# A change to a kernel

A Trainium2 kernel in Tile for eight cores. Each change is traced through the code before it is run; then its result is given, and at the end why.

## The inputs

From the reference program:

~~~python
D_MODEL = 1024
BATCH = 1
SEQ = 1024
DEPTH = 2
DEC_BATCH = 1
DEC_SEQ = 1024
PAST_LEN = 128
N_GROUPS = 4
GROUP_W = D_MODEL // N_GROUPS
HEAD_DIM = 64
CONV_A_W = 3
MLA_HEADS = GROUP_W // HEAD_DIM
MLA_NOPE = 64
MLA_ROPE = 32
MLA_V = GROUP_W // MLA_HEADS
MLA_Q_RANK = 3 * D_MODEL // 16
MLA_KV_RANK = D_MODEL // 8
ROPE_THETA = 10000.0
CONV_C_W = 31
SWA_HEADS = GROUP_W // HEAD_DIM
SWA_KV_HEADS = 2
SWA_G = SWA_HEADS // SWA_KV_HEADS
WINDOW = 128
BLOCK = 128
N_BUCKETS = 32
MAX_DIST = 128
EPS = 1e-6
NEG = -1e30
IN_SIZES = (
    GROUP_W, GROUP_W, GROUP_W, GROUP_W,
    MLA_Q_RANK, MLA_KV_RANK, MLA_ROPE, GROUP_W,
    GROUP_W, GROUP_W, GROUP_W,
    SWA_HEADS * HEAD_DIM, SWA_KV_HEADS * HEAD_DIM,
    SWA_KV_HEADS * HEAD_DIM, GROUP_W,
)
IN_WIDTH = sum(IN_SIZES)
kernel_name = "hybrid_parallel_group_encoder"
_drawn_inputs = setup_float32
def setup_float32(seed: int = 0) -> dict:
    key = jax.random.key(0)
    ks = jax.random.split(key, 20)
    f = jnp.float32
    nrm = lambda k, shape, sc: jax.random.normal(k, shape, f) * sc
    return {
        "x_prompt": jax.random.normal(ks[0], (BATCH, SEQ, D_MODEL), f),
        "x_sample": jax.random.normal(ks[1], (DEC_BATCH, DEC_SEQ, D_MODEL), f),
        "g_pre": 1.0 + nrm(ks[2], (DEPTH, D_MODEL), 0.01),
        "g_post": 1.0 + nrm(ks[3], (DEPTH, D_MODEL), 0.01),
        "w_in": nrm(ks[4], (DEPTH, D_MODEL, IN_WIDTH), D_MODEL ** -0.5),
        "w_out": nrm(ks[5], (DEPTH, N_GROUPS * GROUP_W, D_MODEL), (N_GROUPS * GROUP_W) ** -0.5),
        "conv_a_w": nrm(ks[6], (DEPTH, CONV_A_W, GROUP_W), CONV_A_W ** -0.5),
        "conv_a_b": nrm(ks[7], (DEPTH, GROUP_W), 0.01),
        "mla_g_q": 1.0 + nrm(ks[8], (DEPTH, MLA_Q_RANK), 0.01),
        "mla_w_q_up": nrm(ks[9], (DEPTH, MLA_Q_RANK, MLA_HEADS * (MLA_NOPE + MLA_ROPE)), MLA_Q_RANK ** -0.5),
        "mla_g_kv": 1.0 + nrm(ks[10], (DEPTH, MLA_KV_RANK), 0.01),
        "mla_w_kv_up": nrm(ks[11], (DEPTH, MLA_KV_RANK, MLA_HEADS * (MLA_NOPE + MLA_V)), MLA_KV_RANK ** -0.5),
        "conf_w_dw": nrm(ks[12], (DEPTH, CONV_C_W, GROUP_W), CONV_C_W ** -0.5),
        "conf_b_dw": nrm(ks[13], (DEPTH, GROUP_W), 0.01),
        "conf_ln_g": 1.0 + nrm(ks[14], (DEPTH, GROUP_W), 0.01),
        "conf_ln_b": nrm(ks[15], (DEPTH, GROUP_W), 0.01),
        "conf_w_pw": nrm(ks[16], (DEPTH, GROUP_W, GROUP_W), GROUP_W ** -0.5),
        "swa_sink": nrm(ks[17], (DEPTH, SWA_HEADS), 0.5),
        "rel_bias": nrm(ks[18], (N_BUCKETS, SWA_HEADS), 0.5),
    }
def setup_float32(seed=0):
    import zlib
    import numpy as np
    out = dict(_drawn_inputs(seed))
    spreads = {}
    factors = {'g_post': 5.161,
     'conv_a_b': 5.527,
     'mla_g_q': 8.0,
     'mla_g_kv': 8.0,
     'conf_b_dw': 4.748,
     'conf_ln_g': 7.963,
     'conf_ln_b': 8.0,
     'swa_sink': 64.0}
    for name, (base, spread) in spreads.items():
        noise = np.random.default_rng([zlib.crc32(name.encode()), seed]).standard_normal(out[name].shape)
        drawn = base * np.exp(spread * noise) if base else spread * noise
        out[name] = __import__('jax').numpy.asarray(drawn.astype(out[name].dtype))
    for name, factor in factors.items():
        out[name] = (out[name] * factor).astype(out[name].dtype)
    return out
def setup_inputs():
    return {k: jnp.asarray(v).astype(jnp.bfloat16) for k, v in setup_float32(0).items()}
~~~

## The kernel

This version passes the check below. Parts that the changes do not touch are left out, as marked.

~~~python
import math
import numpy as np
import ml_dtypes
import concourse.bass as bass
from concourse import mybir
from concourse.replica_groups import get_cc_xor_peer_info
dt = mybir.dt
F32, F32R, F16, BF16, I32 = dt.float32, dt.float32r, dt.float16, dt.bfloat16, dt.int32
AF = mybir.ActivationFunctionType
OP = mybir.AluOpType
AX = mybir.AxisListType
GROUPS = [list(range(8))]
D = 1024
NK = 8
EPS = 1e-6
NEG = -1e30
QS = 96.0 ** -0.5
AB, AC, AH, AG = 0, 256, 512, 768
BQ, BG = 1024, 1376
CVA, CVB, CG = 1632, 1888, 2144
DQ, DK, DV, DG = 2400, 2656, 2784, 2912
R_DW, R_DWB, R_LNG, R_LNB, R_CAW, R_CAB = 0, 62, 64, 66, 68, 74
WARM = 84
M_LO, M_KT, M_V, M_UE, M_AE, M_SZ = 256, 512, 768, 1024, 1084, 1088
def input_shard_spec():
    rows = ("core_b", "hbm")
    return {"x_prompt": (None, rows, None), "x_sample": (None, rows, None)}
def _t5_buckets(rel):
    half, max_exact = 16, 8
    n = np.abs(rel)
    large = max_exact + (np.log(np.maximum(n, 1) / max_exact) / math.log(128 / max_exact) * (half - max_exact)).astype(np.int32)
    large = np.minimum(large, half - 1)
    return (rel > 0).astype(np.int32) * half + np.where(n < max_exact, n, large).astype(np.int32)
def _tables():
    inv = (10000.0 ** (-np.arange(0, 32, 2, dtype=np.float32) / 32)).astype(np.float32)
    ang = np.arange(1024, dtype=np.float32)[:, None] * inv[None, :]
    cos, sin = np.cos(ang).astype(np.float32), np.sin(ang).astype(np.float32)
    qt = np.zeros((4, 128, 2, 256), np.float32)
    kt = np.zeros((4, 128, 2, 2, 32), np.float32)
    for b in range(4):
        r = slice(b * 256, b * 256 + 256)
        c2 = np.concatenate([cos[r], cos[r]], 1).T
        s2 = np.concatenate([sin[r], sin[r]], 1).T
        qt[b, :, 0] = np.tile(c2, (4, 1)) * QS
        qt[b, :, 1] = np.tile(s2, (4, 1)) * QS
        for t in range(2):
            rr = slice(b * 256 + t * 128, b * 256 + t * 128 + 128)
            kt[b, :, t, 0] = np.concatenate([cos[rr], cos[rr]], 1)
            kt[b, :, t, 1] = np.concatenate([-sin[rr], sin[rr]], 1)
    mask = np.zeros((8, 128, 4), np.float32)
    for c in range(8):
        left, right = c % 4 != 0, c % 4 != 3
        mask[c, :, 0] = float(left)
        mask[c, :, 1] = float(right)
        mask[c, :, 2] = 0.0 if left else NEG
        mask[c, :, 3] = 0.0 if right else NEG
    rel = np.arange(512) - 255
    oh = np.zeros((33, 512), np.float32)
    oh[_t5_buckets(rel), np.arange(512)] = 1.0
    oh[32] = np.where(np.abs(rel) <= 128, 0.0, NEG)
    ident = np.eye(128, dtype=np.float32)
    return qt, kt, mask, oh.astype(ml_dtypes.bfloat16), ident, ident[::-1].copy().astype(ml_dtypes.bfloat16)
def kernel(tc, ins, outs):
    nc = tc.nc
    V, S, G, T, SP = nc.vector, nc.scalar, nc.gpsimd, nc.tensor, nc.sync
    NOSYNC = mybir.DependencyInfo(mybir.DependencyClass.NoSync, mybir.DependencyReason.DATA)
    first = {}
    def mm(out, lhsT, rhs, bank, start=False, stop=False):
        key = id(bank)
        is_first = key not in first
        i = T.matmul(out, lhsT, rhs, start=is_first, stop=stop, skip_group_check=True)
        if is_first:
            first[key] = (i, bank)
        else:
            tc.add_manual_dep(i.ins, first[key][0].ins.name, NOSYNC, reason="bank start")
        return i
    qt_np, kt_np, mask_np, oh_np, id_np, anti_np = _tables()
    qt_d = nc.inline_tensor(qt_np, name="tqt")
# ... lines 79 to 83 left out
    btab = nc.dram_tensor("btab", [4, 512], BF16)
    spid = SP.partition_id()
    gpid = G.partition_id()
    apid = S.partition_id()
    vpid = V.partition_id()
    stream = vpid // 4
    astream = apid // 4
    base = stream * 4
    sbase = (spid // 4) * 4
    left = (vpid + 7) % 8
    right = (vpid + 1) % 8
    with tc.sbuf_pool(name="c", bufs=1) as cp, tc.sbuf_pool(name="w", bufs=1) as wp, \
            tc.sbuf_pool(name="r", bufs=2) as rp, tc.psum_pool(name="ps", bufs=3) as pp:
        def bank(tag="p"):
            return pp.tile([128, 512], F32, name="b" + tag, tag=tag, bufs={"p": 3, "s": 3, "o": 2}[tag])
        wcols = {}
        def load_w(l, name, lo, n, eng):
            if n == 256:
                t = wp.tile([128, NK, n], BF16, name="wcol", tag="wcol", bufs=5)
            else:
                t = wp.tile([128, NK, n], BF16, name="w_" + name)
            eng.dma_start(t[:], ins["w_in"][l, :, lo:lo + n].rearrange("(k p) n -> p k n", p=128))
            wcols[name] = t
        GROUPS_W = [("B", BQ, 352), ("Dkv", DK, 256), ("Cvb", CVB, 256), ("Cva", CVA, 256), ("Ah", AH, 256), ("Ac", AC, 256),
                    ("Dq", DQ, 256), ("Ag", AG, 256), ("Ab", AB, 256), ("Dg", DG, 256), ("Cg", CG, 256), ("Bg", BG, 256)]
        order = tc.manual_schedule(engines={mybir.EngineType.SP, mybir.EngineType.Activation, mybir.EngineType.Pool})
        order.__enter__()
        xr = cp.tile([128, 2, D], F32, name="xr")
        xx = rp.tile([128, 2, 2, D], BF16, name="xx", tag="gather", bufs=1)
        idf = cp.tile([128, 128], F32, name="idf")
        stA = cp.tile([4, 256], BF16, name="stA")
        stB = rp.tile([76, 256], BF16, name="stB", tag="cv", bufs=1)
        msk = cp.tile([128, 4], F32, name="msk")
        ktab = cp.tile([128, 2, 2, 32], F32, name="ktab")
        qtab = cp.tile([128, 2, 256], F32, name="qtab")
        gpre = wp.tile([128, D], BF16, name="gpre")
        V.memset(stA[:], 0.0)
        SP.dma_start(xx[:, 0, 0], ins["x_prompt"][0, 0:128])
        S.dma_start(xx[:, 1, 0], ins["x_sample"][0, 0:128])
        SP.dma_start(gpre[:], ins["g_pre"][0:1, :].broadcast_to([128, D]))
        S.dma_start(idf[:], id_d[:, :])
        G.dma_start(msk[:], mask_d[bass.ds(gpid, 1)].rearrange("o p c -> p (o c)"))
        G.dma_start(stA[0:2, 0:192], ins["mla_g_q"][:, :])
        G.dma_start(stA[2:4, 0:128], ins["mla_g_kv"][:, :])
        load_w(0, "B", BQ, 352, SP)
        SP.dma_start(xx[:, 0, 1], ins["x_prompt"][0, 128:256])
        S.dma_start(xx[:, 1, 1], ins["x_sample"][0, 128:256])
        load_w(0, *GROUPS_W[1], SP)
        b4 = spid % 4
        SP.dma_start(ktab[:], kt_d[bass.ds(b4, 1)].rearrange("o p t c d -> p (o t) c d"))
        onesb = cp.tile([128, 128], BF16, name="onesb")
        V.memset(onesb[:], 1.0)
        wb = bank("o")
        for i in range(WARM):
            mm(wb[:, 0:128], onesb[:], onesb[:], wb)
        onesc = cp.tile([128, 128], BF16, name="onesc")
        V.memset(onesc[:], 1.0 / 256)
        mhalf = cp.tile([128, 8], F32, name="mhalf")
        V.memset(mhalf[:], -0.5)
        act0 = cp.tile([128, 1], F32, name="act0")
        S.activation(act0[:], mhalf[:, 0:1], AF.Tanh)
        order.__exit__(None, None, None)
        ss = [rp.tile([128, 2], F32, name="ss") for t in range(2)]
        ssv = []
        for t in range(2):
            xa = xx[:, bass.ds(astream, 1), t, 0:512].rearrange("p o d -> p (o d)")
            xv = xx[:, bass.ds(stream, 1), t, 512:1024].rearrange("p o d -> p (o d)")
            junk = rp.tile([128, 512], BF16, name="junk", tag="th")
            S.activation(junk[:], xa, AF.Square, scale=1.0 / 32, accum_out=ss[t][:, 0:1])
            jv = rp.tile([128, 512], BF16, name="jv", tag="tm")
            V.tensor_tensor_reduce(jv[:], xv, xv, 1.0 / 1024, EPS, OP.mult, OP.add, ss[t][:, 1:2])
            v = rp.tile([128, 1], F32, name="ssv")
            V.tensor_tensor(v[:], ss[t][:, 0:1], ss[t][:, 1:2], OP.add)
            ssv.append(v)
            V.tensor_copy(xr[:, t], xx[:, bass.ds(stream, 1), t].rearrange("p o d -> p (o d)"))
        idb = cp.tile([128, 128], BF16, name="idb")
        PA = cp.tile([128, 2, 4], F32, name="PA")
        idr = cp.tile([128, 128], F32R, name="idr")
        id16 = cp.tile([128, 128], F16, name="id16")
        msg = cp.tile([128, M_SZ], F16, name="msg")
        kTx = cp.tile([128, 512], F16, name="kTx")
        vpd = cp.tile([128, 4, 2, 192], F16, name="vpd")
        qpad = cp.tile([128, 4, 256], F16, name="qpad")
        ux = cp.tile([128, 2, 286], F16, name="ux")
        wx = cp.tile([128, 2, 258], F32, name="wx")
        Kt = cp.tile([128, 4, 1024], F32R, name="Kt")
        Qt = cp.tile([128, 4, 256], F32R, name="Qt")
        Qn = cp.tile([96, 4, 256], F32R, name="Qn")
        Vt = cp.tile([128, 8, 4, 128], F16, name="Vt")
        mz = cp.tile([128, 2, 4, 32], F32R, name="mz")
        PT = cp.tile([128, 2, 76], F32, name="PT")
        PW = cp.tile([128, 2, 62], BF16, name="PW")
        PTh = cp.tile([128, 2, 76], F32, name="PTh")
        sinkb = cp.tile([128, 8], BF16, name="sinkb")
        rb = cp.tile([33, 4], BF16, name="rb")
        oh = rp.tile([33, 512], BF16, name="oh", tag="a1p", bufs=1)
        bsb = rp.tile([4, 512], BF16, name="bsb", tag="a2p", bufs=1)
        anti = rp.tile([128, 128], BF16, name="anti", tag="zh")
        bias = cp.tile([128, 2, 4, 384], BF16, name="bias")
        hank = wp.tile([128, 4, 384], BF16, name="hank", tag="wout")
        sinks = cp.tile([128, 2, 2, 4], F32, name="sinks")
        def late_setup():
            V.tensor_copy(idb[:], idf[:])
            b = bank()
# ... lines 188 to 193 left out
            V.tensor_copy(PT[:].rearrange("p c r -> p (c r)"), b[:, 0:152])
            V.tensor_scalar(PTh[:], PT[:], 0.5, None, OP.mult)
            V.tensor_copy(PW[:], PTh[:, :, 0:62])
            V.tensor_copy(idr[:], idf[:])
# ... lines 198 to 201 left out
            S.dma_start(btab[:, :], bsb[:])
            S.dma_start(hank[:], bass.AP(btab, 0, [[1, 128], [512, 4], [1, 384]]))
            for t in range(2):
                V.tensor_copy(sinks[:, :, t, :], sinkb[:].rearrange("p (l h) -> p l h", l=2))
        def bias_setup():
            for h in range(4):
                tb = bank()
                mm(tb[:, 0:384], anti[:], hank[:, h], tb)
                S.copy(bias[:, 0, h], tb[:, 0:384])
                V.tensor_copy(bias[:, 1, h], bias[:, 0, h])
            V.tensor_scalar(bias[:, 0, :, 0:128], bias[:, 0, :, 0:128], msk[:, 2:3], None, OP.add)
            V.tensor_scalar(bias[:, 1, :, 256:384], bias[:, 1, :, 256:384], msk[:, 3:4], None, OP.add)
        def pow_half(v, n, name):
            o = rp.tile([128, n], F32, name=name)
            i = G.tensor_tensor(o[:], v, mhalf[:, 0:n], OP.pow)
            return o, i
        rpow = [None]
        def rms_pow(sums, name):
            v = rp.tile([128, 1], F32, name=name + "_v")
            G.tensor_scalar(v[:], sums[:, 0:1], sums[:, 1:2], EPS, OP.add, OP.add)
            return pow_half(v[:], 1, name)
        def rms_newton(sums, name):
            v = rp.tile([128, 1], F32, name=name + "_v")
            y = rp.tile([128, 1], F32, name=name)
            z = rp.tile([128, 1], F32, name=name + "_z")
            V.tensor_scalar(v[:], sums[:, 0:1], sums[:, 1:2], EPS, OP.add, OP.add)
            V.tensor_scalar(z[:].bitcast(I32), v[:].bitcast(I32), 1, None, OP.logical_shift_right)
            V.tensor_scalar(y[:].bitcast(I32), z[:].bitcast(I32), -1, 0x5f3759df, OP.mult, OP.add)
            for _ in range(3):
                V.scalar_tensor_tensor(z[:], y[:], y[:], v[:], OP.mult, OP.mult)
                V.tensor_scalar(z[:], z[:], -0.5, 1.5, OP.mult, OP.add)
                V.tensor_tensor(y[:], y[:], z[:], OP.mult)
            return y
        def tr(out, src, b):
            key = id(b)
            i = T.transpose(out, src, idf[:])
            if key not in first:
                first[key] = (i, b)
            return i
        def new_h():
            return (rp.tile([128, NK, 256], F16, name="hT", bufs=1),
                    rp.tile([128, NK, 256], F16, name="hL", tag="hL", bufs=1))
        def xT(t, hT, hL, g):
            ts = slice(t * 128, (t + 1) * 128)
            if g is gpre:
                rstd, rpow[0] = pow_half(ssv[t][:], 1, "rstd")
            else:
                rstd, rpow[0] = rms_pow(ss[t], "rstd")
            xn = xns[:, t]
            for kq in range(2):
                hs = slice(kq * 512, kq * 512 + 512)
                V.scalar_tensor_tensor(xn[:, hs], xr[:, t, hs], rstd[:], g[:, hs], OP.mult, OP.mult)
                b = bank("o")
                for j in range(4):
                    k = kq * 4 + j
                    tr(b[:, j * 128:(j + 1) * 128], xn[:, k * 128:(k + 1) * 128], b)
                bv = b[:].rearrange("p (j q) -> p j q", j=4)
                S.copy(hT[:, kq * 4:kq * 4 + 4, ts], bv)
                V.tensor_tensor(hL[:, kq * 4:kq * 4 + 4, ts], bv, hT[:, kq * 4:kq * 4 + 4, ts], OP.subtract)
        for l in range(2):
            spo = tc.manual_schedule(engines={mybir.EngineType.SP})
            spo.__enter__()
            for nme, lo, n in GROUPS_W[2 if l == 0 else 0:6]:
                load_w(l, nme, lo, n, SP)
            qu = wp.tile([128, 2, 384], BF16, name="qu")
            SP.dma_start(qu[:, 0], ins["mla_w_q_up"][l, 0:128])
            SP.dma_start(qu[0:64, 1], ins["mla_w_q_up"][l, 128:192])
            SP.dma_start(qu[64:128, 1], ins["mla_w_q_up"][l, 128:192])
            kvu = wp.tile([128, 512], BF16, name="kvu")
            if l == 0:
                SP.dma_start(rb[0:32], ins["rel_bias"][:, :])
                SP.dma_start(oh[:], oh_d[:, :])
                SP.dma_start(sinkb[:], ins["swa_sink"][:, :].rearrange("l h -> (l h)").unsqueeze(0).broadcast_to([128, 8]))
                SP.dma_start(qtab[:], qt_d[bass.ds(b4, 1)].rearrange("o p c q -> p (o c) q"))
                SP.dma_start(anti[:], anti_d[:, :])
                V.memset(rb[32:33], 1.0)
            SP.dma_start(kvu[:], ins["mla_w_kv_up"][l])
            for nme, lo, n in GROUPS_W[6:]:
                load_w(l, nme, lo, n, SP)
            if l == 0:
                gnext = wp.tile([128, D], BF16, name="gpre")
                SP.dma_start(gnext[:], ins["g_pre"][1:2, :].broadcast_to([128, D]))
            wpw = wp.tile([128, 2, 256], BF16, name="wpw")
            SP.dma_start(wpw[:], ins["conf_w_pw"][l].rearrange("(k p) n -> p k n", p=128))
            gpost = wp.tile([128, D], BF16, name="gpost")
            SP.dma_start(gpost[:], ins["g_post"][l:l + 1, :].broadcast_to([128, D]))
            spo.__exit__(None, None, None)
            W = dict(wcols)
            if l == 0:
                hT, hL = new_h()
                xns = rp.tile([128, 2, D], F32, name="xns", tag="Gk", bufs=1)
                for t in range(2):
                    xT(t, hT, hL, gpre)
                with tc.issue_after(rpow[0].ins):
                    G.dma_start(stB[R_DW:R_DW + 62], ins["conf_w_dw"][:, :, :].rearrange("l k c -> (l k) c"))
                    G.dma_start(stB[R_DWB:R_DWB + 2], ins["conf_b_dw"][:, :])
# ... lines 298 to 304 left out
            qA = rp.tile([128, 2, 256], F16, name="qA", bufs=1)
            qB = rp.tile([128, 256], F16, name="qB", bufs=1)
            krm = rp.tile([96, 256], F32, name="krm", bufs=1)
# ... lines 308 to 311 left out
            def lat(t):
                ts = slice(t * 128, (t + 1) * 128)
                b = bank("s")
                for k in range(NK):
                    mm(b[:, 0:352], hT[:, k, ts], W["B"][:, k], b)
                for k in range(NK):
                    mm(b[:, 0:352], hL[:, k, ts], W["B"][:, k], b)
                s2 = rp.tile([128, 2], F32, name="s2")
                jk = rp.tile([128, 192], F16, name="jk")
                S.activation(jk[:], b[:, 0:192], AF.Square, scale=192.0 ** -0.5, accum_out=s2[:, 0:1])
                S.activation(jk[:, 0:128], b[:, 192:320], AF.Square, scale=128.0 ** -0.5, accum_out=s2[:, 1:2])
                v2 = rp.tile([128, 2], F32, name="v2")
                G.tensor_scalar(v2[:], s2[:], 1.0, EPS, OP.mult, OP.add)
                r2, r2pow = pow_half(v2[:], 2, "r2")
                nb = rp.tile([128, 352], F32, name="nb", tag="tm")
                ra = rp.tile([128, 32], F32, name="ra")
                rb2 = rp.tile([128, 32], F32, name="rb2")
                V.tensor_tensor(ra[:], b[:, 320:352], ktab[:, t, 0], OP.mult)
                V.tensor_tensor(rb2[:, 0:16], b[:, 336:352], ktab[:, t, 1, 0:16], OP.mult)
                V.tensor_tensor(rb2[:, 16:32], b[:, 320:336], ktab[:, t, 1, 16:32], OP.mult)
                V.tensor_tensor(nb[:, 192:224], ra[:], rb2[:], OP.add)
                V.tensor_scalar(nb[:, 0:192], b[:, 0:192], r2[:, 0:1], None, OP.mult)
                S.activation(nb[:, 224:352], b[:, 192:320], AF.Copy, scale=r2[:, 1:2])
                nbs[t] = nb
                return r2pow
            def proj2(w, b):
                for c in range(2):
                    for k in range(NK):
                        mm(b[:, c * 256:(c + 1) * 256], w[:, k, c * 128:(c + 1) * 128], hT[:, k], b)
            def dkv(t, b):
                for k in range(NK):
                    mm(b[:, t * 128:(t + 1) * 128], W["Dkv"][:, k, 0:128], hT[:, k, t * 128:(t + 1) * 128], b)
                for k in range(NK):
                    mm(b[:, 256 + t * 128:384 + t * 128], hT[:, k, t * 128:(t + 1) * 128], W["Dkv"][:, k, 128:256], b)
            def projt(w, t, b):
                for c in range(2):
                    for k in range(NK):
                        mm(b[:, c * 256 + t * 128:c * 256 + (t + 1) * 128], w[:, k, c * 128:(c + 1) * 128], hT[:, k, t * 128:(t + 1) * 128], b)
# ... lines 350 to 355 left out
            if l == 0:
                with tc.issue_after(r2pow.ins):
                    for h in range(4):
                        G.memset(Kt[96:97, h].bitcast(F32), 1.0)
# ... lines 360 to 370 left out
            for t in range(2):
                ts = slice(t * 128, (t + 1) * 128)
                nb = nbs[t]
                tb = bank("s")
# ... lines 375 to 384 left out
            th = rp.tile([128, 512], F16, name="th", tag="th")
            S.activation(th[:], bvb[:], AF.Tanh, scale=0.5)
            b = bva
            V.scalar_tensor_tensor(ux[:, :, 15:271], th[:].rearrange("p (c q) -> p c q", c=2), 1.0, b[:].rearrange("p (c q) -> p c q", c=2), OP.add, OP.mult)
            uev = msg[:, M_UE:M_UE + 60].rearrange("p (c e) -> p c e", c=2)
            V.tensor_copy(uev[:, :, 0:15], ux[:, :, 15:30])
# ... lines 391 to 393 left out
            ahs = rp.tile([128, 512], F32, name="ahs", tag="tm")
# ... lines 395 to 401 left out
            Gt = rp.tile([128, 8, M_SZ], F16, name="Gt", tag="gather", bufs=1)
            Gk = rp.tile([96, 8, 256], F32, name="Gk", tag="Gk", bufs=1)
            with tc.collective(replica_groups=GROUPS, shared_outs=[Gt[:], Gk[64:96]], sems=1) as cc:
                (recv,) = cc.sems
                cc.remote_dma_broadcast_einops(Gk[64:96], krm[64:96], remote_sem=recv, repeat="R p f -> S p R f")
                cc.remote_dma_broadcast_einops(Gt[:], msg[:], remote_sem=recv, repeat="R p f -> S p R f")
                trig = cc.last_trigger
                cc.wait_inc(recv, 32, acquire=[Gt[:], Gk[64:96]])
            dg = wp.tile([128, 2, 31, 128], BF16, name="dg", tag="dg")
            def diag(eng, c, k0, k1):
                n = k1 - k0
                eng.tensor_tensor(dg[:, c, k0:k1], idb[:].unsqueeze(1).broadcast_to([128, n, 128]),
                                  PW[:, c, l * 31 + k0:l * 31 + k1].unsqueeze(2).broadcast_to([128, n, 128]), OP.mult)
            diag(V, 0, 0, 16)
# ... lines 416 to 421 left out
            def gate(name):
                b = bank()
                proj2(W[name], b)
                th = rp.tile([128, 512], F16, name="th", tag="th")
                S.activation(th[:], b[:], AF.Tanh, scale=0.5)
                g = rp.tile([128, 512], F16, name="g_" + name, bufs=1)
                V.scalar_tensor_tensor(g[:], th[:], 1.0, b[:], OP.add, OP.mult)
                gates[name] = g
            def qproj(out, lhs, b):
                mm(out, lhs(0), qA[:, 0], b)
                mm(out, lhs(0), qA[:, 1], b)
                mm(out, lhs(1), qB[:], b)
            qsw = wp.tile([128, 2, 4, 32], BF16, name="qsw")
            qu4 = qu[:].rearrange("p k (h c) -> p k h c", h=4)
            qun = wp.tile([128, 2, 4, 64], BF16, name="qun")
            qur = wp.tile([128, 2, 4, 32], BF16, name="qur")
            kvn = wp.tile([128, 4, 64], BF16, name="kvn")
# ... lines 439 to 454 left out
            rq1 = rp.tile([128, 256], F32, name="rq1", tag="tm")
            rq2 = rp.tile([128, 256], F32, name="rq2", tag="tm")
# ... lines 457 to 471 left out
            abg = rp.tile([128, 512], F16, name="abg", bufs=1)
# ... lines 473 to 480 left out
            kvs = rp.tile([128, 4, 512], F16, name="kvs", tag="hL", bufs=1)
# ... lines 482 to 486 left out
            wout = wp.tile([128, NK, D], BF16, name="wout", tag="wout")
# ... lines 488 to 494 left out
            for c in range(2):
                a1 = rp.tile([128, 256], F32, name="a1", tag="a1p", bufs=1)
                a2 = rp.tile([128, 256], F32, name="a2", tag="a2p", bufs=1)
                w3 = [PT[:, c, R_CAW + l * 3 + k:R_CAW + l * 3 + k + 1] for k in range(3)]
                G.tensor_scalar(a1[:], wx[:, c, 0:256], w3[0], PT[:, c, R_CAB + l:R_CAB + l + 1], OP.mult, OP.add)
                for k in (1, 2):
                    G.tensor_scalar(a2[:], wx[:, c, k:k + 256], w3[k], 1.0, OP.mult, OP.mult)
                    G.tensor_tensor(a1[:], a1[:], a2[:], OP.add)
                G.tensor_tensor(ya[:, c * 256:(c + 1) * 256], a1[:], abg[:, c * 256:(c + 1) * 256], OP.mult)
            m8 = rp.tile([128, 2, 4], F32, name="m8")
            n8 = rp.tile([128, 2, 4], F32, name="n8")
            s8 = rp.tile([128, 2, 4], F32, name="s8")
            e8 = rp.tile([128, 2, 4], F32, name="e8")
            r8 = rp.tile([128, 2, 4], F32, name="r8")
            Ps = {}
            def swa_scores(t):
                for h in range(4):
                    b = bank()
                    mm(b[:, 0:384], qpad[:, h, t * 128:(t + 1) * 128], kTx[:, t * 128:t * 128 + 384], b)
                    Sb = rp.tile([128, 384], F32, name="Sb", bufs=2)
                    V.tensor_tensor_reduce(Sb[:], b[:, 0:384], bias[:, t, h], 1.0, sinks[:, l, t, h:h + 1], OP.add, OP.max, m8[:, t, h:h + 1])
                    G.tensor_scalar(n8[:, t, h:h + 1], m8[:, t, h:h + 1], -1.0, 0.0, OP.mult, OP.add)
                    P = rp.tile([128, 384], F16, name="Pw", bufs=8)
                    S.activation(P[:], Sb[:], AF.Exp, bias=n8[:, t, h:h + 1], accum_out=s8[:, t, h:h + 1])
                    Ps[t, h] = P
                G.tensor_tensor(e8[:, t], sinks[:, l, t], n8[:, t], OP.add)
                S.activation(e8[:, t], e8[:, t], AF.Exp)
                G.tensor_tensor(r8[:, t], s8[:, t], e8[:, t], OP.add)
                V.reciprocal(r8[:, t], r8[:, t])
            kvu4 = kvu[:].rearrange("p (h c) -> p h c", h=4)
            def keys(p):
                for half in range(2):
                    b = bank("s")
                    for s in range(2):
                        for part in range(2):
                            mm(b[:, s * 256:(s + 1) * 256], kvn[:, 2 * p:2 * p + 2].rearrange("p h c -> p (h c)"), kvs[:, half * 2 + s, part * 256:(part + 1) * 256], b)
                    hs = slice(half * 512, half * 512 + 512)
                    (V.tensor_copy if p == 0 else S.copy)(Kt[0:64, 2 * p, hs], b[0:64])
                    S.copy(Kt[0:64, 2 * p + 1, hs], b[64:128])
            mp = rp.tile([128, 2, 4], F32, name="mp")
            def maxima(h):
                for t in range(2):
                    ts = slice(t * 128, (t + 1) * 128)
                    bd, b0 = bank("p"), bank("s")
                    mm(bd[:], Qt[0:96, h, ts], Kt[0:96, h, 512:1024], bd)
                    mm(bd[:], Qn[0:96, h, ts], Kt[0:96, h, 0:512], bd)
                    mm(b0[:], Qt[0:96, h, ts], Kt[0:96, h, 0:512], b0)
                    rl = rp.tile([128, 512], F32, name="rl", tag="tm")
                    S.activation(rl[:], bd[:], AF.Relu)
                    jx = rp.tile([128, 512], BF16, name="jx", tag="th")
                    V.tensor_tensor_reduce(jx[:], b0[:], rl[:], 1.0, -3.0e38, OP.add, OP.max, mp[:, t, h:h + 1])
            def values(s):
                b = bank("s")
                for i in range(2):
                    mm(b[:, i * 256:(i + 1) * 256], kvs[:, s, i * 128:(i + 1) * 128], kvu4[:, :, 64:128], b)
                bv = b[:].rearrange("p (i g e c) -> p i g e c", i=2, g=2, e=2)
                Vv = Vt[:, 2 * s:2 * s + 2].rearrange("p i (g e) c -> p i g e c", e=2)
                S.copy(Vv[:, :, :, 0, 0:64], bv[:, :, :, 0])
                S.copy(Vv[:, :, :, 1, 64:128], bv[:, :, :, 1])
# ... lines 554 to 561 left out
            for s in range(4):
                values(s)
            V.tensor_scalar(mz[:, :, :, 0], mp[:], -1.0, None, OP.mult)
            b = bank("s")
            for t in range(2):
                mm(b[:, t * 128:(t + 1) * 128], mz[:, t].rearrange("p h c -> p (h c)"), idr[:], b)
            for h in range(4):
                (S.copy if h % 2 else V.tensor_copy)(Qt[96:97, h], b[32 * h:32 * h + 1, 0:256])
            cv = rp.tile([128, 2, 256], F16, name="cv", tag="cv", bufs=1)
            cb = bank("o")
            for c in range(2):
                for k in range(31):
                    mm(cb[:, c * 256:(c + 1) * 256], dg[:, c, k], ux[:, c, k:k + 256], cb)
            for c in range(2):
                S.activation(cv[:, c], cb[:, c * 256:(c + 1) * 256], AF.Identity, bias=PT[:, c, R_DWB + l:R_DWB + l + 1])
            yd = gates["Dg"]
            ydp = bank("o")
            for t in range(2):
                for h in range(4):
                    dr = rp.tile([128, 128], F16, name="dr", bufs=4)
# ... lines 582 to 585 left out
                    PTd = rp.tile([128, 384], F16, name="PTd", bufs=2)
                    (S.copy if h % 2 else V.tensor_copy)(PTd[:], b[:, 0:384])
                    g = h // 2
                    lo = 64 if h % 2 == 0 else 0
                    for k in range(3):
                        mm(ydp[:, g * 256 + t * 128:g * 256 + (t + 1) * 128], vpd[:, t + k, g, lo:lo + 128], PTd[:, k * 128:(k + 1) * 128], ydp)
# ... lines 592 to 595 left out
            xc = rp.tile([128, 2, 256], F16, name="xc", bufs=1)
            V.tensor_tensor(xc[:], cv[:], mb[:, 0:256].unsqueeze(1).broadcast_to([128, 2, 256]), OP.subtract)
            sq = rp.tile([128, 2, 256], F16, name="sq", tag="th")
# ... lines 599 to 602 left out
            lv = rp.tile([128, 2], F32, name="lv")
            V.tensor_scalar(lv[:], mb[:, 256:258], EPS, None, OP.add)
            lr, _ = pow_half(lv[:], 2, "lr")
            rbk = bank()
            for t in range(2):
                dl = rp.tile([128, 128], F16, name="dl")
                V.tensor_scalar(dl[:], id16[:], lr[:, t:t + 1], None, OP.mult)
                mm(rbk[:, t * 128:(t + 1) * 128], onesb[:], dl[:], rbk)
            V.tensor_tensor(xc[:], xc[:], rbk[:, 0:256].unsqueeze(1).broadcast_to([128, 2, 256]), OP.mult)
            zt = rp.tile([128, 2, 256], F16, name="zt", tag="cv", bufs=1)
            for c in range(2):
                gi, bi = R_LNG + l, R_LNB + l
                zh = rp.tile([128, 256], F16, name="zh", tag="zh")
                S.activation(zh[:], xc[:, c], AF.Tanh, scale=PTh[:, c, gi:gi + 1], bias=PTh[:, c, bi:bi + 1])
                za = rp.tile([128, 256], F16, name="za")
                V.tensor_scalar(za[:], xc[:, c], PT[:, c, gi:gi + 1], PT[:, c, bi:bi + 1], OP.mult, OP.add)
                V.scalar_tensor_tensor(zt[:, c], zh[:], 1.0, za[:], OP.add, OP.mult)
            b = bank()
            for c in range(2):
# ... lines 622 to 627 left out
            def ybfin(p, t):
                O = Os[p]
                sm = rp.tile([128, 128], F32, name="sm")
                rc = rp.tile([128, 128], F32, name="rc")
                cs = slice(p * 256 + t * 128, p * 256 + (t + 1) * 128)
                oe, oo = slice(t * 128, (t + 1) * 128), slice(256 + t * 128, 256 + (t + 1) * 128)
                S.copy(sm[0:64], O[64:128, oe])
                S.copy(sm[64:128], O[0:64, oo])
                V.reciprocal(rc[:], sm[:])
                V.scalar_tensor_tensor(rc[:], rc[:], 0.5, gates["Bg"][:, cs], OP.mult, OP.mult)
                V.tensor_tensor(yb[0:64, cs], O[0:64, oe], rc[0:64], OP.mult)
                V.tensor_tensor(yb[64:128, cs], O[64:128, oo], rc[64:128], OP.mult)
            for p in range(2):
                O = bank("o")
                for e in range(2):
                    h = 2 * p + e
                    for kk in range(4):
# ... lines 645 to 648 left out
                        P = rp.tile([128, 512], F16, name="Pm", bufs=3)
# ... lines 650 to 659 left out
            if l == 1:
                xo2 = rp.tile([128, 2, D], BF16, name="xo", tag="hL", bufs=1)
            bks = {}
            for t in range(2):
                for half in range(2):
                    bks[t, half] = bank("p" if t == 0 else "s")
            def wo(t, lst):
                for half in range(2):
                    b = bks[t, half]
                    for (k, y, c) in lst:
                        i = mm(b[:], y[:, c * 256 + t * 128:c * 256 + (t + 1) * 128], wout[:, k, half * 512:(half + 1) * 512], b)
                return i
            ss_next = []
            def post(t):
                sp = rp.tile([128, 2], F32, name="spost")
                tms = []
                for half in range(2):
                    hs = slice(half * 512, (half + 1) * 512)
                    b = bks[t, half]
                    jp = rp.tile([128, 512], F16, name="jp", tag="th")
                    S.activation(jp[:], b[:], AF.Square, scale=1.0 / 32, accum_out=sp[:, half:half + 1])
                    tm = rp.tile([128, 512], F32, name="tm", tag="tm", bufs=2)
                    V.tensor_tensor(tm[:], b[:], gpost[:, hs], OP.mult)
                    tms.append(tm)
                if l == 1 and t == 1:
                    ro, pi = rms_newton(sp, "ron"), None
                else:
                    ro, pi = rms_pow(sp, "ro")
                sst = rp.tile([128, 2], F32, name="ss")
                ss_next.append(sst)
                for half in range(2):
                    hs = slice(half * 512, (half + 1) * 512)
                    V.scalar_tensor_tensor(xr[:, t, hs] if l == 0 else xo2[:, t, hs], tms[half][:], ro[:], xr[:, t, hs], OP.mult, OP.add)
                    if l == 0:
                        jn = rp.tile([128, 512], F16, name="jn", tag="th")
                        S.activation(jn[:], xr[:, t, hs], AF.Square, scale=1.0 / 32, accum_out=sst[:, half:half + 1])
                return pi
            wo(0, early)
            ybfin(1, 0)
            w0 = wo(0, last)
            powi = post(0)
            ybfin(1, 1)
            with tc.issue_after(w0.ins):
                wo(1, early)
                wo(1, last)
            if l == 0:
                ss = ss_next
                hT, hL = new_h()
                xns = rp.tile([128, 2, D], F32, name="xns", tag="Gk", bufs=1)
                xT(0, hT, hL, gnext)
                post(1)
                xT(1, hT, hL, gnext)
            else:
                post(1)
        Go = [(rp if t == 0 else wp).tile([128, 8, D], BF16, name="Go", tag="gather" if t == 0 else "dg", bufs=1) for t in range(2)]
        with tc.issue_after(powi.ins):
            with tc.collective(replica_groups=GROUPS, shared_outs=[Go[0][:], Go[1][:]], sems=4) as cc:
                for arm in tc.SwitchCoreId([mybir.EngineType.Pool], n=512):
                    rank = arm.logical % 8
                    if rank == 0:
                        cc.wait_entry_barrier(synchronizes=[])
                        for t in range(2):
                            cc.wait_inc(cc.sems[t], 3 * 16, acquire=[Go[t][:, 1:4]])
                            cc.wait_inc(cc.sems[2 + t], 4 * 8, acquire=[Go[t][:, 4:8]])
                    else:
                        peer = get_cc_xor_peer_info(arm.logical, rank, node_id_4=arm.node_id_4)
                        assert peer.peer_dma_mask.bit_count() == (16 if rank < 4 else 8)
                        for t in range(2):
                            cc.remote_dma(Go[t][:, rank], xo2[:, t], remote_sem=cc.sems[t if rank < 4 else 2 + t], pid=peer.peer_pid,
                                          routing_id=peer.peer_routing_id, dma_engine_mask=peer.peer_dma_mask)
        first_core = 1 - (spid + 7) // 8
        first_core_a = 1 - (apid + 7) // 8
        oo = [[outs[s][0].rearrange("(c t p) d -> t p c d", t=2, p=128)[t] for t in range(2)] for s in range(2)]
        tail = tc.manual_schedule(engines={mybir.EngineType.SP, mybir.EngineType.Activation})
        tail.__enter__()
        for t in range(2):
            SP.dma_start(oo[0][t][:, 0:1], xo2[:, t:t + 1], cond=first_core)
        for t in range(2):
            SP.dma_start(oo[0][t][:, 1:4], Go[t][:, 1:4], cond=first_core)
            S.dma_start(oo[1][t], Go[t][:, 4:8], cond=first_core_a)
        tail.__exit__(None, None, None)
~~~

## The check

Each version is built for the chip and then run in the instruction-level simulator with its race detector on. The run must end, and the outputs must be finite and agree with the reference within bounds. A version can fail by a data race, a semaphore race, a deadlock, NaN or inf, wrong values, a read of memory that it has not written, or a refusal by the build. The simulator fills memory that was never written with NaN and refuses most reads of bytes that still belong to an earlier tile. Tile gives a tile its slot at its first write; tiles of one tag take their slots in the order in which the code first writes them, while other ready work may be reordered; a deadlock over slots is found when the kernel is built.

## Change 1, to the kernel above

~~~diff
--- before.py
+++ after.py
@@ -109,7 +109,7 @@
         order = tc.manual_schedule(engines={mybir.EngineType.SP, mybir.EngineType.Activation, mybir.EngineType.Pool})
         order.__enter__()
         xr = cp.tile([128, 2, D], F32, name="xr")
-        xx = rp.tile([128, 2, 2, D], BF16, name="xx", tag="gather", bufs=1)
+        xx = [rp.tile([128, 2, D], BF16, name="xx", tag="gather" if t == 0 else "hL", bufs=1) for t in range(2)]
         idf = cp.tile([128, 128], F32, name="idf")
         stA = cp.tile([4, 256], BF16, name="stA")
         stB = rp.tile([76, 256], BF16, name="stB", tag="cv", bufs=1)
@@ -118,16 +118,16 @@
         qtab = cp.tile([128, 2, 256], F32, name="qtab")
         gpre = wp.tile([128, D], BF16, name="gpre")
         V.memset(stA[:], 0.0)
-        SP.dma_start(xx[:, 0, 0], ins["x_prompt"][0, 0:128])
-        S.dma_start(xx[:, 1, 0], ins["x_sample"][0, 0:128])
+        SP.dma_start(xx[0][:, 0], ins["x_prompt"][0, 0:128])
+        S.dma_start(xx[0][:, 1], ins["x_sample"][0, 0:128])
         SP.dma_start(gpre[:], ins["g_pre"][0:1, :].broadcast_to([128, D]))
         S.dma_start(idf[:], id_d[:, :])
         G.dma_start(msk[:], mask_d[bass.ds(gpid, 1)].rearrange("o p c -> p (o c)"))
         G.dma_start(stA[0:2, 0:192], ins["mla_g_q"][:, :])
         G.dma_start(stA[2:4, 0:128], ins["mla_g_kv"][:, :])
         load_w(0, "B", BQ, 352, SP)
-        SP.dma_start(xx[:, 0, 1], ins["x_prompt"][0, 128:256])
-        S.dma_start(xx[:, 1, 1], ins["x_sample"][0, 128:256])
+        SP.dma_start(xx[1][:, 0], ins["x_prompt"][0, 128:256])
+        S.dma_start(xx[1][:, 1], ins["x_sample"][0, 128:256])
         load_w(0, *GROUPS_W[1], SP)
         b4 = spid % 4
         SP.dma_start(ktab[:], kt_d[bass.ds(b4, 1)].rearrange("o p t c d -> p (o t) c d"))
@@ -146,8 +146,8 @@
         ss = [rp.tile([128, 2], F32, name="ss") for t in range(2)]
         ssv = []
         for t in range(2):
-            xa = xx[:, bass.ds(astream, 1), t, 0:512].rearrange("p o d -> p (o d)")
-            xv = xx[:, bass.ds(stream, 1), t, 512:1024].rearrange("p o d -> p (o d)")
+            xa = xx[t][:, bass.ds(astream, 1), 0:512].rearrange("p o d -> p (o d)")
+            xv = xx[t][:, bass.ds(stream, 1), 512:1024].rearrange("p o d -> p (o d)")
             junk = rp.tile([128, 512], BF16, name="junk", tag="th")
             S.activation(junk[:], xa, AF.Square, scale=1.0 / 32, accum_out=ss[t][:, 0:1])
             jv = rp.tile([128, 512], BF16, name="jv", tag="tm")
@@ -155,7 +155,7 @@
             v = rp.tile([128, 1], F32, name="ssv")
             V.tensor_tensor(v[:], ss[t][:, 0:1], ss[t][:, 1:2], OP.add)
             ssv.append(v)
-            V.tensor_copy(xr[:, t], xx[:, bass.ds(stream, 1), t].rearrange("p o d -> p (o d)"))
+            V.tensor_copy(xr[:, t], xx[t][:, bass.ds(stream, 1)].rearrange("p o d -> p (o d)"))
         idb = cp.tile([128, 128], BF16, name="idb")
         PA = cp.tile([128, 2, 4], F32, name="PA")
         idr = cp.tile([128, 128], F32R, name="idr")
@@ -220,18 +220,6 @@
             v = rp.tile([128, 1], F32, name=name + "_v")
             G.tensor_scalar(v[:], sums[:, 0:1], sums[:, 1:2], EPS, OP.add, OP.add)
             return pow_half(v[:], 1, name)
-        def rms_newton(sums, name):
-            v = rp.tile([128, 1], F32, name=name + "_v")
-            y = rp.tile([128, 1], F32, name=name)
-            z = rp.tile([128, 1], F32, name=name + "_z")
-            V.tensor_scalar(v[:], sums[:, 0:1], sums[:, 1:2], EPS, OP.add, OP.add)
-            V.tensor_scalar(z[:].bitcast(I32), v[:].bitcast(I32), 1, None, OP.logical_shift_right)
-            V.tensor_scalar(y[:].bitcast(I32), z[:].bitcast(I32), -1, 0x5f3759df, OP.mult, OP.add)
-            for _ in range(3):
-                V.scalar_tensor_tensor(z[:], y[:], y[:], v[:], OP.mult, OP.mult)
-                V.tensor_scalar(z[:], z[:], -0.5, 1.5, OP.mult, OP.add)
-                V.tensor_tensor(y[:], y[:], z[:], OP.mult)
-            return y
         def tr(out, src, b):
             key = id(b)
             i = T.transpose(out, src, idf[:])
@@ -682,9 +670,16 @@
                     V.tensor_tensor(tm[:], b[:], gpost[:, hs], OP.mult)
                     tms.append(tm)
                 if l == 1 and t == 1:
-                    ro, pi = rms_newton(sp, "ron"), None
-                else:
-                    ro, pi = rms_pow(sp, "ro")
+                    v = rp.tile([128, 1], F32, name="ro_v")
+                    V.tensor_scalar(v[:], sp[:, 0:1], sp[:, 1:2], EPS, OP.add, OP.add)
+                    ro = rp.tile([128, 1], F32, name="ro")
+                    def fin():
+                        G.tensor_tensor(ro[:], v[:], mhalf[:, 0:1], OP.pow)
+                        for half in range(2):
+                            hs = slice(half * 512, (half + 1) * 512)
+                            V.scalar_tensor_tensor(xo2[:, t, hs], tms[half][:], ro[:], xr[:, t, hs], OP.mult, OP.add)
+                    return fin
+                ro, pi = rms_pow(sp, "ro")
                 sst = rp.tile([128, 2], F32, name="ss")
                 ss_next.append(sst)
                 for half in range(2):
@@ -694,6 +689,26 @@
                         jn = rp.tile([128, 512], F16, name="jn", tag="th")
                         S.activation(jn[:], xr[:, t, hs], AF.Square, scale=1.0 / 32, accum_out=sst[:, half:half + 1])
                 return pi
+            def gather(fin):
+                g = [(rp if t == 0 else wp).tile([128, 8, D], BF16, name="Go", tag="gather" if t == 0 else "dg", bufs=1) for t in range(2)]
+                with tc.collective(replica_groups=GROUPS, shared_outs=[g[0][:], g[1][:]], sems=4) as cc:
+                    for arm in tc.SwitchCoreId([mybir.EngineType.Pool, mybir.EngineType.DVE], n=512):
+                        rank = arm.logical % 8
+                        if rank == 0:
+                            fin()
+                            cc.wait_entry_barrier(synchronizes=[])
+                            for t in range(2):
+                                cc.wait_inc(cc.sems[t], 3 * 16, acquire=[g[t][:, 1:4]])
+                                cc.wait_inc(cc.sems[2 + t], 4 * 8, acquire=[g[t][:, 4:8]])
+                        else:
+                            peer = get_cc_xor_peer_info(arm.logical, rank, node_id_4=arm.node_id_4)
+                            assert peer.peer_dma_mask.bit_count() == (16 if rank < 4 else 8)
+                            for t in range(2):
+                                if t == 1:
+                                    fin()
+                                cc.remote_dma(g[t][:, rank], xo2[:, t], remote_sem=cc.sems[t if rank < 4 else 2 + t], pid=peer.peer_pid,
+                                              routing_id=peer.peer_routing_id, dma_engine_mask=peer.peer_dma_mask)
+                return g
             wo(0, early)
             ybfin(1, 0)
             w0 = wo(0, last)
@@ -710,23 +725,7 @@
                 post(1)
                 xT(1, hT, hL, gnext)
             else:
-                post(1)
-        Go = [(rp if t == 0 else wp).tile([128, 8, D], BF16, name="Go", tag="gather" if t == 0 else "dg", bufs=1) for t in range(2)]
-        with tc.issue_after(powi.ins):
-            with tc.collective(replica_groups=GROUPS, shared_outs=[Go[0][:], Go[1][:]], sems=4) as cc:
-                for arm in tc.SwitchCoreId([mybir.EngineType.Pool], n=512):
-                    rank = arm.logical % 8
-                    if rank == 0:
-                        cc.wait_entry_barrier(synchronizes=[])
-                        for t in range(2):
-                            cc.wait_inc(cc.sems[t], 3 * 16, acquire=[Go[t][:, 1:4]])
-                            cc.wait_inc(cc.sems[2 + t], 4 * 8, acquire=[Go[t][:, 4:8]])
-                    else:
-                        peer = get_cc_xor_peer_info(arm.logical, rank, node_id_4=arm.node_id_4)
-                        assert peer.peer_dma_mask.bit_count() == (16 if rank < 4 else 8)
-                        for t in range(2):
-                            cc.remote_dma(Go[t][:, rank], xo2[:, t], remote_sem=cc.sems[t if rank < 4 else 2 + t], pid=peer.peer_pid,
-                                          routing_id=peer.peer_routing_id, dma_engine_mask=peer.peer_dma_mask)
+                Go = gather(post(1))
         first_core = 1 - (spid + 7) // 8
         first_core_a = 1 - (apid + 7) // 8
         oo = [[outs[s][0].rearrange("(c t p) d -> t p c d", t=2, p=128)[t] for t in range(2)] for s in range(2)]
~~~

### Trace

1. Hunks, in order.
 - `xx` becomes two tiles `[128, 2, D]` BF16: `xx[0]` on tag `gather`, `xx[1]` on tag `hL`, both in `rp` with bufs=1.
 - The four input DMAs address `xx[t][:, stream]`.
 - `xa`, `xv` and the copy into `xr` follow the new indexing.
 - `rms_newton` is removed.
 - `post` at l=1, t=1 computes `v`, makes the tile `ro`, and returns a closure `fin` holding a Pool pow and two Vector writes of `xo2[:, 1]`.
 - `gather(fin)` holds the final collective. `SwitchCoreId` now covers Pool and DVE, and `fin()` sits in every arm.
 - The old block after the loop goes, with its `tc.issue_after(powi.ins)`. `Go` comes from `gather(post(1))`.

2. Sizes of the split. `xx[t]` takes 2 × 1024 × 2 = 4096 bytes per partition. Tag `hL` otherwise holds `hL` (8 × 256 × 2 = 4096), `kvs` (4 × 512 × 2 = 4096) and `xo2` (4096). Tag `gather` is sized by `Gt` (8 × 1088 × 2 = 17408). Neither grows, and the tags `ron`, `ron_v` and `ron_z` disappear, so space shrinks slightly.

3. Coverage of the reads. Writers of `xx[0]`: `SP.dma_start(xx[0][:, 0], ...0:128)` and `S.dma_start(xx[0][:, 1], ...)`. Writers of `xx[1]`: the same pair with rows 128:256. For t=0, stream 0, `xa` reads `xx[0][:, 0, 0:512]`, `xv` reads columns 512:1024, and the copy reads all 1024. For t=1, stream 1, the reads hit `xx[1][:, 1]`. The old `[:, stream, t]` held the same rows. The register index spans two entries, both written, and the rearranged shapes are `[128, 512]` and `[128, 1024]`.

4. Can tag `hL` lock up with one slot? The first writes come as `xx[1]`, then layer 0's `hL`, whose first write is `V.tensor_tensor(hL[:, kq * 4:...` in `xT(0)`. The readers of `xx[1]` are the Square, the `tensor_tensor_reduce` and the copy into `xr[:, 1]`. None needs `hL` or anything from `xT(0)`. Their scratch (`junk` on `th`, `jv` on `tm`) has two slots per tag and is consumed at once. The manual ordering has exited before them. No cycle forms. The extra wait costs time only.

5. Tag `gather`: `xx[0]`, then `Gt`, then `Gt` of layer 1, then `Go[0]`. The sequence is unchanged, and a smaller tile in the slot makes no difference.

6. Values of the new `post`. `v` = sum0 + sum1 + EPS on Vector, then `G.tensor_tensor(ro[:], v[:], mhalf[:, 0:1], OP.pow)` raises it to -0.5, as `pow_half` does. All operands are SBUF fp32 `[128, 1]`, and Pool touches no PSUM. `b` is read before `fin` by the Square and the multiply by `gpost`. `sp` has both columns written by `accum_out` before `v` is formed. The result is the same function that Newton approximated.

7. Closure names. `fin` uses `t` from `post`, which is 1 in the call `post(1)`. The `t` loop in `gather` is a different scope, so calling `fin()` there at t=0 or t=1 still writes `xo2[:, 1]`. `half` and `hs` are local to `fin`. `ro` is not rebound after the return. `tms` holds the two tiles of this call. For other calls the code runs on to `ro, pi = rms_pow(sp, "ro")`, so `powi` and layer 0 are intact.

8. Do the `tms` slots survive until `fin`? Tag `tm` has two slots: post(0) takes both, and post(1) takes both after post(0)'s two `scalar_tensor_tensor` reads. No later tile of tag `tm` is created, and both live into the switch, up to `fin`'s reads.

9. Tile `ro` is made outside the switch, but its first write is inside an arm, and each arm repeats it. Could one arm own the slot and another not? Tag `ro` also served post(0) and layer 0 at the same `[128, 1]` fp32 size with two slots. On a given core exactly one arm runs, and each arm contains write then read: pow, then two Vector uses. No runtime path reads `ro` unwritten. How the builder joins slot and semaphore state across arms is not visible; the Trainium skill does not say. This remains a risk, not a finding.

10. Rank 0 by hand. DVE and Pool both enter arm 0. Pool computes `ro` after `v`, DVE writes `xo2[:, 1, 0:512]` and then `512:1024`, and Pool goes to `wait_entry_barrier`. Next come `wait_inc(cc.sems[0], 48)`, `sems[2]` 32, `sems[1]` 48, `sems[3]` 32. Senders: ranks 1 to 3 with mask 16 give 3 × 16 = 48 on `sems[t]`, and ranks 4 to 7 with mask 8 give 4 × 8 = 32 on `sems[2 + t]`. Counts match. Each t has its own semaphores, so different t cannot fill each other's waits.

11. Rank 1, then rank 7. Pool sends `xo2[:, 0]`, which post(0) wrote before the switch. Then `fin()` is traced, then the send of `xo2[:, 1]`. The second send reads bytes DVE wrote in the same arm. DVE is now in the switch's engine list, so those writes are in the arm too, and a tracked read-after-write semaphore from DVE to Pool orders them. Rank 7 differs in `sems[2 + t]`, its mask and its slot of `g[t]`. The first send reads half t=0 while DVE writes half t=1: 2048-byte disjoint ranges.

12. Is there a cycle between cores? Senders may hold Pool at the entry barrier before their pow. What must each core supply to that barrier? Readiness of `Go[0]` and `Go[1]`: the slots of `Gt` and `dg`, whose readers are the layer 1 edge, `kvs` and convolution work. None needs the final `fin` or a peer's send. Rank 0 does `fin()` before the barrier, and this needs only `v`, `mhalf`, `tms` and `xr`, all local. DVE inside the arm waits for Pool's pow, and Pool waits for `v`, issued by DVE before the switch. No loop.

13. Removed waits. `rms_newton` ran on Vector alone and carried no fence for others. The `issue_after(powi.ins)` edge was NoSync and concerned Pool order only. Could the switch now reach Pool ahead of post(0)'s pow and stall it? The block reads `xo2[:, 0]`, produced through that pow, and `v`, which follows on Vector. As a unit the switch comes behind both by data. Readiness signals were exempt from that edge and depend on slot release, so dropping it removes no data ordering.

14. The tail. `SP.dma_start(oo[0][t][:, 0:1], xo2[:, t:t + 1], cond=first_core)` reads `xo2[:, 1]` after the switch, written in whichever arm ran. The other stores read `Go[t][:, 1:4]` and `4:8`, acquired by the waits in the rank 0 arm and stored only on core 0. Indices and row mapping are unchanged. `idf`, `lat` and the omitted lines involve none of the altered names as far as the printed code shows.

15. Weighing. No certain fault appears. The split input tiles close on sizes and reader order, and the semaphore counts stay 48 and 32. The riskiest new access is the second `remote_dma` of `xo2[:, 1]`, fed by Vector writes in the same arm. It is closed by `[mybir.EngineType.Pool, mybir.EngineType.DVE]` together with `if t == 1: fin()` placed before the send. What remains is the builder's treatment of writes repeated over arms, including the first write of `ro`. The forecast is that the version passes.

Verdict before the run: it passes the check (chance of passing: 74 in 100).

### Result

The version passed the check.

## Why change 1 passed

A near version read memory that it had not written, or went out of bounds:

~~~text
concourse.bass_interp.WorkerFailure: Worker process crashed during simulation: 2 (exit code 1), 3 (exit code 1), 8 (exit code 1)
Worker 2 raised RuntimeError: Attempt to read data for sbuf tensor xo_2543 (id: 381) accessed memory that's potentially conflicting with
- kvs_1989 (line 469, id: 289)
(The other workers' errors are in this exception's `raised`, and on stderr.)
~~~

From that version to this one (the hunks that bear on the fault; one other is left out):

~~~diff
--- before.py
+++ after.py
@@ -670,5 +670,15 @@
                     V.tensor_tensor(tm[:], b[:], gpost[:, hs], OP.mult)
                     tms.append(tm)
-                ro, pi = rms_pow(sp, "ro") if finish is None else finish(sp)
+                if l == 1 and t == 1:
+                    v = rp.tile([128, 1], F32, name="ro_v")
+                    V.tensor_scalar(v[:], sp[:, 0:1], sp[:, 1:2], EPS, OP.add, OP.add)
+                    ro = rp.tile([128, 1], F32, name="ro")
+                    def fin():
+                        G.tensor_tensor(ro[:], v[:], mhalf[:, 0:1], OP.pow)
+                        for half in range(2):
+                            hs = slice(half * 512, (half + 1) * 512)
+                            V.scalar_tensor_tensor(xo2[:, t, hs], tms[half][:], ro[:], xr[:, t, hs], OP.mult, OP.add)
+                    return fin
+                ro, pi = rms_pow(sp, "ro")
                 sst = rp.tile([128, 2], F32, name="ss")
                 ss_next.append(sst)
@@ -680,29 +690,24 @@
                         S.activation(jn[:], xr[:, t, hs], AF.Square, scale=1.0 / 32, accum_out=sst[:, half:half + 1])
                 return pi
-            Go = []
-            def gather(sp):
-                v = rp.tile([128, 1], F32, name="ro_v")
-                V.tensor_scalar(v[:], sp[:, 0:1], sp[:, 1:2], EPS, OP.add, OP.add)
-                o = rp.tile([128, 1], F32, name="rol")
-                Go.extend((rp if t == 0 else wp).tile([128, 8, D], BF16, name="Go", tag="gather" if t == 0 else "dg", bufs=1) for t in range(2))
-                with tc.issue_after(powi.ins):
-                    with tc.collective(replica_groups=GROUPS, shared_outs=[Go[0][:], Go[1][:]], sems=4) as cc:
-                        for arm in tc.SwitchCoreId([mybir.EngineType.Pool], n=512):
-                            rank = arm.logical % 8
-                            if rank == 0:
-                                G.tensor_tensor(o[:], v[:], mhalf[:, 0:1], OP.pow)
-                                cc.wait_entry_barrier(synchronizes=[])
-                                for t in range(2):
-                                    cc.wait_inc(cc.sems[t], 3 * 16, acquire=[Go[t][:, 1:4]])
-                                    cc.wait_inc(cc.sems[2 + t], 4 * 8, acquire=[Go[t][:, 4:8]])
-                            else:
-                                peer = get_cc_xor_peer_info(arm.logical, rank, node_id_4=arm.node_id_4)
-                                assert peer.peer_dma_mask.bit_count() == (16 if rank < 4 else 8)
-                                for t in range(2):
-                                    cc.remote_dma(Go[t][:, rank], xo2[:, t], remote_sem=cc.sems[t if rank < 4 else 2 + t], pid=peer.peer_pid,
-                                                  routing_id=peer.peer_routing_id, dma_engine_mask=peer.peer_dma_mask)
-                                    if t == 0:
-                                        G.tensor_tensor(o[:], v[:], mhalf[:, 0:1], OP.pow)
-                return o, None
+            def gather(fin):
+                g = [(rp if t == 0 else wp).tile([128, 8, D], BF16, name="Go", tag="gather" if t == 0 else "dg", bufs=1) for t in range(2)]
+                with tc.collective(replica_groups=GROUPS, shared_outs=[g[0][:], g[1][:]], sems=4) as cc:
+                    for arm in tc.SwitchCoreId([mybir.EngineType.Pool, mybir.EngineType.DVE], n=512):
+                        rank = arm.logical % 8
+                        if rank == 0:
+                            fin()
+                            cc.wait_entry_barrier(synchronizes=[])
+                            for t in range(2):
+                                cc.wait_inc(cc.sems[t], 3 * 16, acquire=[g[t][:, 1:4]])
+                                cc.wait_inc(cc.sems[2 + t], 4 * 8, acquire=[g[t][:, 4:8]])
+                        else:
+                            peer = get_cc_xor_peer_info(arm.logical, rank, node_id_4=arm.node_id_4)
+                            assert peer.peer_dma_mask.bit_count() == (16 if rank < 4 else 8)
+                            for t in range(2):
+                                if t == 1:
+                                    fin()
+                                cc.remote_dma(g[t][:, rank], xo2[:, t], remote_sem=cc.sems[t if rank < 4 else 2 + t], pid=peer.peer_pid,
+                                              routing_id=peer.peer_routing_id, dma_engine_mask=peer.peer_dma_mask)
+                return g
             wo(0, early)
             ybfin(1, 0)
@@ -721,5 +726,5 @@
                 xT(1, hT, hL, gnext)
             else:
-                post(1, gather)
+                Go = gather(post(1))
         first_core = 1 - (spid + 7) // 8
         first_core_a = 1 - (apid + 7) // 8
~~~

The order of `fin()` and the second send was the easiest thing to break. In the near version `post(1, gather)` called `finish(sp)` first. That traced both `cc.remote_dma(..., xo2[:, t], ...)` calls, while the Vector writes of `xo2[:, 1]` stood after the return. The send for t=1 therefore had no earlier write to depend on. `xo2` shares tag `hL`, bufs=1, with `kvs`, so its second half still held `kvs` bytes. The message says exactly this: the read of `xo_2543` conflicts with `kvs_1989`. It does not name the reader, but `xo2` is read only by the two sends and by the tail's stores. Those stores, and the send for t=0, stand after the writes of what they read, so the send for t=1 is the one left.

Now `if t == 1: fin()` places the pow and both `V.scalar_tensor_tensor(xo2[:, t, hs], ...)` before the send. Adding `mybir.EngineType.DVE` to the switch lets the Vector writes sit inside the arm. Tile then derives the wait from Vector to Pool. In arm 0 `fin()` also comes before the join, so the tail's `xo2[:, t:t + 1]` read follows a write.

The deciding rule, that a dependency exists only on accesses already traced, comes from the code and how Tile tracks them; the refusal of stale bytes comes from the message. As called here, `cc.wait_inc` holds no engine itself, so it blocks nothing in arm 0.

The trace in hindsight. The deciding step is 11: `fin()` is traced before the send of `xo2[:, 1]`, with Vector in the switch's engine list, which is the order the near version lacked. Recounted: 3 × 16 = 48, 4 × 8 = 32, 8 × 1088 × 2 = 17408, 4096 bytes for each `hL` user, 2048 bytes per half of `xo2`. The pass settles step 9's doubt about `ro` being first written in each arm, for the builder and simulator only. Step 12 rested partly on left-out lines, since the readers of `Gt` are not printed; step 13's order for the switch as a unit was partly an inference. No chip run is shown.

To carry over. When a send is moved into a helper or switch arm, check that every write of its source is traced before it, in that arm or earlier, and that the writing engine is in the switch's list if the write is inside. A single-slot tag shared with an earlier tile turns a late write into a stale read.
